# A change to a kernel

A Trainium2 kernel in raw Bass. Each change is traced through the code before it is run; then its result is given, and at the end why.

## The inputs

From the reference program:

~~~python
D_MODEL = 1024
BATCH = 1
SEQ = 512
DEPTH = 1
N_META = 16
D_MIX = 2 * D_MODEL
D_SSD = D_MIX // 2
SSD_HEAD_DIM = 64
SSD_HEADS = D_SSD // SSD_HEAD_DIM
SSD_GROUPS = 2
SSD_HEADS_PER_GROUP = SSD_HEADS // SSD_GROUPS
SSD_STATE = 128
SSD_CONV = 4
SSD_CHUNK = 256
D_XBC = D_SSD + 2 * SSD_GROUPS * SSD_STATE
D_S5 = D_MIX - D_SSD
S5_GROUP_WIDTH = 16
S5_GROUPS = D_S5 // S5_GROUP_WIDTH
S5_STATE = 64
D_FF = 4 * D_MODEL
D_IN_PROJ = D_SSD + D_XBC + SSD_HEADS + D_S5
NORM_EPS = 1e-5
DT_MIN = 0.001
DT_MAX = 0.1
_first_inputs = first_inputs
_narrow_inputs = first_inputs
DEPTH_2 = 2
CTX_LEN = 256
GRID_W = 64
CONV_DIM = 512
CONV_K = 31
NA_HEADS = 8
HEAD_DIM = 64
NA_DIM = NA_HEADS * HEAD_DIM
NA_KH_MAX = 8
NA_KW = 16
ROPE_THETA = 10000.0
FFN_DIM = 2816
FFN_CONV_K = 3
N_BRANCH = 2
EPS = 1e-6
GLU_END = 2 * CONV_DIM
QKV_END = GLU_END + 3 * NA_DIM
IN_DIM = QKV_END + N_BRANCH * D_MODEL
_drawn_inputs = setup_inputs
def setup_inputs(seed=0):
    out = dict(first_inputs(seed))
    for name, value in second_inputs(seed + 1).items():
        if name != "x":
            out[name + "_2"] = value
    return out
def setup_inputs(seed=0):
    import zlib
    import numpy as np
    out = dict(_drawn_inputs(seed))
    spreads = {}
    factors = {'lam_re': 6.675,
     'ctx_2': 2.748,
     'norm1_g_2': 8.0,
     'conv_dw_b_2': 8.0,
     'conv_ln_g_2': 8.0,
     'conv_ln_b_2': 8.0,
     'na_rpb_2': 8.0,
     'norm2_g_2': 6.392,
     'ffn_dw_b_2': 6.896,
     'final_norm_g_2': 2.837}
    for name, (base, spread) in spreads.items():
        noise = np.random.default_rng([zlib.crc32(name.encode()), seed]).standard_normal(out[name].shape)
        drawn = base * np.exp(spread * noise) if base else spread * noise
        out[name] = jnp.asarray(drawn.astype(out[name].dtype))
    for name, factor in factors.items():
        out[name] = (out[name] * factor).astype(out[name].dtype)
    return out
~~~

## The kernel

This version passes the check below. Parts that the changes do not touch are left out, as marked.

~~~python
import itertools
import math
import numpy as np
import concourse.bass as bass
import concourse.mybir as mybir
from concourse.alu_op_type import AluOpType as ALU
F32 = mybir.dt.float32
F32R = mybir.dt.float32r
ACT = mybir.ActivationFunctionType
AX = mybir.AxisListType
P = 128
DM = 1024
NT = DM // P
# ... lines 14 to 25 left out
NPAIR = S5_G // 2
# ... lines 27 to 34 left out
NH, DH = 8, 64
# ... lines 36 to 41 left out
R = 4
# ... lines 43 to 70 left out
CONST = {"ident": 0, "ones": 128, "ones512": 256, "tri": 384, "rot": 512, "cos": 640, "sin": 1152, "keep": 1664}
NCONST = 1664 + NCH * CHUNK
class Steps:
    def __init__(self, sem, names, first=0):
        self.sem, self.names, self.n = sem, names, len(names)
# ... lines 76 to 82 left out
    def past(self, step, i=0, back=0):
        return (i + (self.first + CREDIT - back)) * self.n + self.names.index(step) + 1
def build(nc, A, out, ud, yd, pd):
# ... lines 86 to 96 left out
    wraw = at("wraw", [P, R, 8, P], 0)
    whi = at("whi", [P, R, 8, P], 16 * K, F32R)
    wlo = at("wlo", [P, R, 8, P], 32 * K, F32R)
# ... lines 100 to 107 left out
    O_HH = O_X + 2 * XB
    O_HL = O_HH + 16 * K
    hhi = at("hhi", [P, NT, SEQ], O_HH, F32R)
    h1 = at("h1", [P, NT, SEQ], O_HH)
    hlo = at("hlo", [P, NT, SEQ], O_HL, F32R)
# ... lines 113 to 123 left out
    SC = O_KC + 8 * K
    ps = nc.alloc_psum_tensor("ps", [P, 8, 512], F32)
    ident = cst[:, CONST["ident"]:CONST["ident"] + P]
    ones = cst[:, CONST["ones"]:CONST["ones"] + P]
    ones512 = cst[:, CONST["ones512"]:CONST["ones512"] + P]
# ... lines 129 to 133 left out
    def col(name, k=0):
        return vec[:, bass.ds(VEC[name][0] + k, 1)]
    def colr(name, n, k=0):
        return vec[:, VEC[name][0] + k:VEC[name][0] + k + n]
# ... lines 138 to 140 left out
    unit_done = [sem(f"unit_done{s}") for s in range(R)]
    acc_free = [sem(f"acc_free{s}") for s in range(R)]
# ... lines 143 to 178 left out
    def split_hi(act, g, i=0, rb=0):
# ... lines 180 to 183 left out
        act.wait_ge(unit_done[s], rnd + 1)
        act.activation(whi[:, s], wraw[:, s], ACT.Copy).then_inc(hi_done[s], 1)
    def split_lo(pool, g, i=0, rb=0):
# ... lines 187 to 190 left out
        pool.tensor_tensor(wlo[:, s], wraw[:, s], whi[:, s].bitcast(F32), ALU.subtract).then_inc(lo_done[s], 1)
    def pool_units(pool, U, n, per=4):
# ... lines 193 to 196 left out
    def act_units(act, U, n, per=4):
        def body(i):
            for j in range(per):
                split_hi(act, U + j + R, i, per // R)
        loop(act, min(n, (N_UNITS - R - U) // per), body)
    def parts_of(s, T, wide):
        if not wide:
            return [(s, 0, T)]
        return [(2 * s, 0, T)] if T <= 512 else [(2 * s, 0, HALF), (2 * s + 1, HALF, TM)]
    def hi_split(pe, g, i, rb):
        pe.wait_ge(hi_done[slot(g, i, rb)[0]], split_round(g, i, rb) + 1)
    def lo_split(pe, g, i, rb):
# ... lines 209 to 215 stand in the diff
        def product(w, x, kt, start, stop):
            parts = [(s + R * (kt // 4), 0, T)] if dual else parts_of(s, T, wide)
            for bank, a, b in parts:
                last = pe.matmul(ps[:, bank, 0:b - a], w[:, s, kt], x[:, kt, c0 + a:c0 + b], start=start, stop=stop)
            if more:
                last = second(pe, s, w, more[x is xl], kt, start, stop)
# ... lines 222 to 231 stand in the diff
        for kt in range(nk):
            last = product(wlo, xh, kt, False, kt % 4 == 3 if dual else kt == nk - 1)
        last.then_inc(unit_done[s], 1)
    def second(pe, s, w, part, kt, start, stop):
        return pe.matmul(ps[:, R + s, 0:CTX], w[:, s, kt], part[:, kt], start=start, stop=stop)
    def pe_quad(pe, g, i, rb, xh, xl, T, nk=8, hi=None, lo=None, wide=False, c0=0, more=None, between=None, held=None, early=None):
        tail = nk - 2
        def product(j, w, x, kt, start=False, stop=False):
            s = slot(g + j, i, rb)[0]
            for bank, a, b in parts_of(s, T, wide):
                last = pe.matmul(ps[:, bank, 0:b - a], w[:, s, kt], x[:, kt, c0 + a:c0 + b], start=start, stop=stop)
            if more:
                last = second(pe, s, w, more[x is xl], kt, start, stop)
            return last
        if whole(g):
            for kt in range(tail):
                if hi is not None:
                    hi(pe, kt)
                for j in range(R):
# ... lines 251 to 253 left out
                    product(j, wraw, xh, kt, start=kt == 0)
            if between:
                between()
            for j in range(R):
                for kt in range(tail, nk):
                    if j == 0 and hi is not None:
                        hi(pe, kt)
                    last = product(j, wraw, xh, kt, stop=kt == nk - 1)
                last.then_inc(unit_done[slot(g + j, i, rb)[0]], 1)
# ... lines 263 to 266 left out
        for kt in range(tail):
# ... lines 268 to 272 left out
            for j in units:
                if kt == 0:
                    ready(j)
                product(j, whi, xh, kt, start=kt == 0)
            if lo is not None:
                lo(pe, kt)
            for j in units:
                product(j, whi, xl, kt)
            if kt:
                for j in units:
                    if kt == 1:
                        lo_split(pe, g + j, i, rb)
                    product(j, wlo, xh, kt - 1)
# ... lines 286 to 294 left out
        for j in range(R):
# ... lines 296 to 304 left out
            if slot(g + j)[0] != held:
                last.then_inc(unit_done[slot(g + j, i, rb)[0]], 1)
    def read_out(g, i=0, rb=0, back=0):
        return slot(g, i, rb)[1] + 2 - back
    def all_freed(eng, U):
        for s in range(R):
            eng.wait_ge(acc_free[s], (U - 1 - s) // R + 2 if U > s else 1)
# ... lines 312 to 341 left out
    def norm_act(act, n, T, eps, split=True, shift=None, dst=None, sums=6, one=False):
        norm_root_act(act, n, T, eps, sums)
        if T > 512:
            act.wait_ge(n_row.sem, n_row.past("row", n))
            act.activation(flat(nrs[:, 0:T], T), ps[:, 6:8, 0:HALF], ACT.Copy).then_inc(n_root.sem, 1)
# ... lines 347 to 349 left out
    def norm_root_act(act, n, T, eps, sums=6):
# ... lines 351 to 357 left out
    def norm_hi_act(act, n, kt, T, shift=None, dst=None, one=False):
        act.wait_ge(n_t.sem, n_t.past("t", t_before[n] + kt))
        b = shift(kt) if shift else 0.0
        act.activation((x1 if one else (dst or (xhi, xlo))[0])[:, kt, 0:T], ntt[:, kt % 2, 0:T], ACT.Identity, bias=b).then_inc(n_hi.sem, 1)
    def raw_hi_act(act, n, kt, src, g, dst):
        act.activation(dst[:, kt, 0:SEQ], src(kt), ACT.Copy, scale=g(kt)).then_inc(n_hi.sem, 1)
# ... lines 364 to 368 left out
    def raw_lo_dve(dve, n, kt, src, g, hi, lo):
        dve.wait_ge(n_hi.sem, n_hi.past("hi", hi_before[n] + kt))
        dve.scalar_tensor_tensor(lo[:, kt, 0:SEQ], src(kt), g(kt), hi[:, kt, 0:SEQ].bitcast(F32), ALU.mult, ALU.subtract).then_inc(n_lo.sem, 1)
# ... lines 372 to 374 left out
    def norm_sums_pe(pe, n, T, bank=6):
# ... lines 376 to 387 left out
    def norm_dve(dve, n, src, T, gain, split=True, shift=None, dst=None, one=False):
# ... lines 389 to 409 left out
        for kt in range(NT):
            dve.scalar_tensor_tensor(src(kt), src(kt), gain(kt), r, ALU.mult, ALU.mult).then_inc(n_fin.sem, 1)
        dve.drain()
    def norm_scale_dve(dve, n, src, T, gain, shift=None, dst=None, one=False, also=None):
# ... lines 414 to 420 left out
        for kt in range(NT):
# ... lines 422 to 425 left out
            if not one:
                b = shift(kt) if shift else 0.0
                dve.scalar_tensor_tensor(ylo[:, kt, 0:T], t(kt), b, yhi[:, kt, 0:T].bitcast(F32),
                                         ALU.add, ALU.subtract).then_inc(n_lo.sem, 1)
# ... lines 430 to 447 left out
                    lo=lambda pe, kt: pe.wait_ge(n_lo.sem, n_lo.past("lo", lo_before[NORM[name]] + kt)))
# ... lines 449 to 471 left out
        pe_quad(pe, U_U, 0, 0, xhi, xlo, TM, wide=True, **normed("mix"))
        loop_u(U_U + R, 1, TM)
        pe_unit(pe, U_DT, 0, 0, xhi, xlo, TM, wide=True)
        loop_u(U_XBC, 3, TM)
        loop_u(U_Z, 2, SEQ, N_META)
    def proj_act(act):
        for m in range(NT):
            s, rnd = slot(U_U + m)
            act.wait_ge(unit_done[s], rnd + 2)
            if m >= 2:
                act.wait_ge(s_uw[m % 2], 16 * (m // 2))
            act.activation(uk[:, m % 2].rearrange("p k (a c) -> p a c k", a=2),
                           ps[:, 2 * s:2 * s + 2, 0:HALF].rearrange("p a (c k) -> p a c k", k=LB), ACT.Copy).then_inc(acc_free[s], 1)
            split_hi(act, U_U + m + R)
            act.wait_ge(acc_free[s], read_out(U_U + m))
            act.dma_start(ud[m], uk[:, m % 2].rearrange("p k c -> p (k c)")).then_inc(s_uw[m % 2], 16)
        s, rnd = slot(U_DT)
        act.wait_ge(unit_done[s], rnd + 2)
        act.activation(flat(dtx[:, :], TM), ps[0:16, 2 * s:2 * s + 2, 0:HALF], ACT.Identity, bias=col("dtb")[0:16]).then_inc(acc_free[s], 1)
        act.activation(sp1[:, 0:1], col("alog")[0:16], ACT.Exp).then_inc(s_dta.sem, 1)
# ... lines 492 to 495 left out
        act.activation(dty[:, :], dty[:, :], ACT.Ln, bias=1.0).then_inc(s_dta.sem, 1)
# ... lines 497 to 500 left out
        for m in range(XBC_TILES):
            s, rnd = slot(U_XBC + m)
            act.wait_ge(unit_done[s], rnd + 2)
# ... lines 504 to 506 left out
            act.activation(flat(cac[:, m % 2], TM), acc(s, TM), ACT.Identity, scale=col("cw3", m), bias=col("cb", m)).then_inc(acc_free[s], 1)
# ... lines 508 to 511 left out
        def z_body(i):
            for j in range(4):
                s, rnd = slot(U_Z + j, i, 1)
                act.wait_ge(unit_done[s], rnd + 2)
# ... lines 516 to 518 left out
    def proj_dve(dve):
# ... lines 520 to 536 left out
        for m in range(XBC_TILES):
            j = m % 4
            dve.wait_ge(acc_free[(U_XBC + m) % R], read_out(U_XBC + m))
# ... lines 540 to 574 left out
    def ada_cols(act, a):
        act.wait_ge(f_c.sem, f_c.past("cols", a))
        cols = ps[:, turned_bank(a), 0:24].rearrange("p (j a c) -> p a j c", j=4, a=3)
        act.activation(mod[:, :].rearrange("p l m c -> p (l m c)")[:, 24 * a:24 * a + 24].rearrange("p (a j c) -> p a j c", a=3, j=4),
                       cols, ACT.Copy).then_inc(f_r.sem, 1)
# ... lines 580 to 677 left out
        for kt in range(NT):
# ... lines 679 to 725 left out
    def ssd_keep_act(act, c):
# ... lines 727 to 729 left out
        act.activation(btok[:, :], ps[:, 2, 0:256].rearrange("p (a b) -> p a b", a=2), ACT.Copy).then_inc(d_bt.sem, 1)
# ... lines 731 to 761 left out
        for kt in range(NT):
# ... lines 763 to 784 left out
    def ssd_clamp_dve(dve, c, q):
        dve.wait_ge(d_bc.sem, d_bc.past("bc", 4 * (c - 1) + q))
        dve.tensor_tensor(wd[:, c % 2, heads_of(q)], ps[:, 4 + q % 2].rearrange("p (h l) -> p h l", h=4),
                          adt[:, c, 0, heads_of(q)].unsqueeze(2).to_broadcast([P, 4, CHUNK]), ALU.min).then_inc(d_min.sem, 1)
# ... lines 789 to 794 left out
    def ssd_x_dve(dve, c):
        dve.wait_ge(d_xt.sem, d_xt.past("xt", c))
        last = dve.tensor_tensor(xdt[:, :], ps[:, 0:2].rearrange("p a (h d) -> p (a h) d", d=HEAD),
                                 adt[:, c, 1].unsqueeze(2).to_broadcast([P, 16, HEAD]), ALU.mult)
        if c:
            dve.wait_ge(d_tb.sem, d_tb.past("tb", c))
            dve.tensor_tensor(cbm[:, :], ps[:, 2, 256:512].rearrange("p (a b) -> p a b", a=2),
                              tri.unsqueeze(1).to_broadcast([P, 2, CHUNK]), ALU.mult).then_inc(d_cb.sem, 1)
# ... lines 803 to 817 left out
    def ssd_dve(dve):
# ... lines 819 to 827 left out
        for c in range(1, NCH):
# ... lines 829 to 841 left out
            for g in range(2):
                dve.wait_ge(d_w.sem, d_w.past("w", 2 * (c - 1) + g))
                w = wd[:, c % 2, group(g)]
                dve.tensor_tensor(w, w, cbm[:, g].unsqueeze(1).to_broadcast([P, 8, CHUNK]), ALU.mult).then_inc(d_wm.sem, 1)
# ... lines 846 to 855 left out
        for kt in range(NT):
            raw_lo_dve(dve, NORM["ssd"], kt, ysrc, g1("g_ssd"), hhi, hlo)
    ysrc = lambda kt: Y[:, kt]
    def add_pe(pe, U, n, xh, xl, T, nk=8, hi=None, lo=None, more=None):
        pe_quad(pe, U, 0, 0, xh, xl, T, nk, hi=hi, lo=lo, more=more)
        loop(pe, n - 1, lambda i: [pe_unit(pe, U + R + j, i, 1, xh, xl, T, nk, more=more) for j in range(4)])
    def add_unit_dve(dve, g, i, rb, m, dst, T, gate=None, other=None, r=None):
        s, rnd = slot(g, i, rb)
        dve.wait_ge(unit_done[s], rnd + 2)
# ... lines 865 to 876 left out
    def add_dve(dve, U, n, dst, T, gate=None, other=None):
        loop(dve, n, lambda i: [add_unit_dve(dve, U + j, i, 1, i * 4 + j, dst, T, gate, other) for j in range(4)])
        dve.drain()
    def add_norm_dve(dve, U, n, dst, T, gate=None):
# ... lines 881 to 885 left out
    def add_norm_act(act, U, n, src, T):
        added = lambda e, kt: e.wait_ge(acc_free[(U + kt) % R], read_out(U + kt))
# ... lines 888 to 967 left out
    def s5_sin_act(act):
        act.wait_ge(e_pv.sem, e_pv.past("angle"))
        act.activation(q(SN), q(RR), ACT.Sin)
        act.activation(q(CN), q(Q1), ACT.Sin, bias=col("halfpi"), scale=-1.0).then_inc(e_pa.sem, 1)
# ... lines 972 to 995 left out
    def s5_powers_dve(dve):
# ... lines 997 to 1023 left out
        wide = lambda x: x.unsqueeze(2).to_broadcast([P, NPAIR, 16])
# ... lines 1025 to 1056 left out
            eng.wait_ge(f_l.sem, f_l.past("lo", i - 2))
        eng.dma_start(yf[:, i % 2], yd[i % 2]).then_inc(s_yr[i], 16)
    def s5_tables(dve, i):
# ... lines 1060 to 1062 left out
        def product(o, n, x, w, neg):
            ta, tb, tc, td = (t[:, 0:4 * n * 16].rearrange("p (q k h) -> p q k h", q=4, k=n) for t in (t1, t2, t3, t4))
            xx = tuple(v.unsqueeze(2).to_broadcast([P, 4, n, 16]) for v in x)
            ww = tuple(v.rearrange("p k q -> p q k").unsqueeze(3).to_broadcast([P, 4, n, 16]) for v in w)
            dve.tensor_tensor(ta, xx[0], ww[0], ALU.mult)
            dve.tensor_tensor(tb, xx[1], ww[1], ALU.mult)
            dve.tensor_tensor(tc, xx[0], ww[1], ALU.mult)
            dve.tensor_tensor(td, xx[1], ww[0], ALU.mult)
            dve.drain()
            if neg:
                dve.wait_ge(f_y.sem, f_y.past("y", i, 2))
            dve.tensor_tensor(o[:, 0], ta, tb, ALU.subtract)
            if neg:
                ins = dve.scalar_tensor_tensor(o[:, 1].rearrange("p q k h -> p (q k h)"), tc.rearrange("p q k h -> p (q k h)"),
                                               -1.0, td.rearrange("p q k h -> p (q k h)"), ALU.mult, ALU.subtract)
            else:
                ins = dve.tensor_tensor(o[:, 1], tc, td, ALU.add)
            dve.drain()
            return ins
        product(ba, 8, (s5bar[:, 0, pr], s5bar[:, 1, pr]), (s5pwr[:, 0, :, pr], s5pwr[:, 1, :, pr]), False)
        product(b, 9, (cc5[:, 0, pr], cc5[:, 1, pr]), (s5pw[:, 0, :, pr], s5pw[:, 1, :, pr]), True).then_inc(f_tab.sem, 1)
# ... lines 1084 to 1116 left out
    def s5_lo(dve, i):
        dve.wait_ge(f_h.sem, f_h.past("hi", i))
        dve.tensor_tensor(hlo[:, i], yf[:, i % 2], hhi[:, i].bitcast(F32), ALU.subtract).then_inc(f_l.sem, 1)
# ... lines 1120 to 1179 left out
    def s5_pe(pe):
# ... lines 1181 to 1183 left out
        pe.wait_ge(acc_free[g % R], read_out(g))
# ... lines 1185 to 1188 left out
        for i in range(NT):
            a = ADA_SSD + ADA_HEAD + 8 * i
            more = lambda b, e: ada_pe(pe, a + b, a + e) if i + 1 < NT else None
# ... lines 1192 to 1209 left out
    def s5_bat_act(act, i):
        b = head_bank(i)
        act.wait_ge(f_hd.sem, f_hd.past("bat", i))
        act.activation(bat[:, :], ps[:, b:b + 2].rearrange("p r (q m) -> p r q m", q=4), ACT.Copy).then_inc(f_a.sem, 1)
# ... lines 1214 to 1227 left out
    def s5_hi(act, i):
        act.wait_ge(s_yr[i], 16)
        act.activation(hhi[:, i], yf[:, i % 2], ACT.Copy).then_inc(f_h.sem, 1)
# ... lines 1231 to 1266 left out
    def glu_act(act):
        act.wait_ge(f_l.sem, f_l.past("lo", NT - 1))
        n = NORM["s5"]
        out_done = lambda e, kt: e.wait_ge(acc_free[(U_GLU + 2 * kt) % R], read_out(U_GLU + 2 * kt))
        src = lambda kt: s5o[:, kt]
        for m in range(NT):
# ... lines 1273 to 1275 left out
            act.wait_ge(unit_done[s], rnd + 2)
            act.wait_ge(acc_free[g % R], read_out(g, 0, 0, 1))
            act.activation(sgl[:, m % 2], ps[:, s, :], ACT.Sigmoid, bias=col("b_glu", m + 8)).then_inc(acc_free[s], 1)
# ... lines 1279 to 1287 left out
    def glu_dve(dve):
        n, src = NORM["s5"], lambda kt: s5o[:, kt]
        for m in range(NT):
            g = U_GLU + 2 * m
            s, rnd = slot(g)
            dve.wait_ge(unit_done[s], rnd + 2)
            dve.wait_ge(acc_free[(g + 1) % R], read_out(g + 1))
# ... lines 1295 to 1304 left out
    def out2_act(act):
        n = NORM["mlp"]
        added = lambda e, kt: e.wait_ge(acc_free[(U_OUT2 + kt) % R], read_out(U_OUT2 + kt))
# ... lines 1308 to 1312 left out
        act.wait_ge(unit_done[s], rnd + 2)
        for kt in range(NT):
# ... lines 1315 to 1326 left out
        for kt in range(NT):
# ... lines 1328 to 1330 left out
    def raw_pe(pe, U, n, xh, xl, sums, late=None):
        pe_quad(pe, U, 0, 0, xh, xl, SEQ, early=sums, between=lambda: norm_rows_pe(pe, NORM[n], SEQ), **normed(n))
# ... lines 1333 to 1344 left out
    m_v, m_h, m_l = steps("mlp_square", "v"), steps("mlp_hi", "hi"), steps("mlp_lo", "lo")
    rv = at("rv", [P, 2, SEQ], SC + 4 * K)
    def mlp_pe(pe):
        n = NORM["mlp"]
        def chunk(c, b, last=False):
# ... lines 1350 to 1355 left out
            pe_quad(pe, U_FF + 16 * b + 8, c, 4, hhi, hlo, SEQ, hi=lambda pe, kt: pe.wait_ge(m_h.sem, m_h.past("hi", c * 8 + (8 * b + kt))),
                    lo=lambda pe, kt: pe.wait_ge(m_l.sem, m_l.past("lo", c * 8 + (8 * b + kt))))
# ... lines 1358 to 1364 left out
    def mlp_act(act, context):
        act.dma_start(resc[:, :], A["ctxT"]).then_inc(s_c, 16)
        first = NORM["c0a"]
        def chunk(c):
            for m in range(8):
                act.wait_ge(acc_free[(U_FF + m) % R], read_out(U_FF + m, c, 4))
                act.wait_ge(m_l.sem, m_l.past("lo", c * 8 + m, 2))
                act.activation(rv[:, m % 2], rl[:, m % 2], ACT.Square).then_inc(m_v.sem, 1)
                split_hi(act, U_FF + m + R, c, 4)
                act.wait_ge(m_v.sem, m_v.past("v", c * 8 + m))
                act.activation(hhi[:, m], rv[:, m % 2], ACT.Copy).then_inc(m_h.sem, 1)
# ... lines 1376 to 1385 left out
        for kt in range(NT):
            norm_hi_act(act, first, kt, CTX, context.modv(0), one=True)
        for m in range(NT):
            norm_square(act, NORM["final1"], m, lambda kt: res[:, kt], SEQ,
                        lambda e, kt: e.wait_ge(acc_free[(N_B1 - 8 + kt) % R], read_out(N_B1 - 8 + kt)))
        norm_root_act(act, NORM["final1"], SEQ, "eps5")
    def mlp_dve(dve, context):
        first = NORM["c0a"]
        r = raw_row_dve(dve, NORM["mlp"])
        def scaled(c, m):
            s, rnd = slot(U_FF + m, c, 4)
            dve.wait_ge(unit_done[s], rnd + 2)
            dve.wait_ge(m_v.sem, m_v.past("v", c * 8 + m, 2))
            dve.scalar_tensor_tensor(rl[:, m % 2], ps[:, s, :], 0.0, r, ALU.max, ALU.mult).then_inc(acc_free[s], 1)
        def chunk(c):
            scaled(c, 0)
            for m in range(8):
                if m + 1 < 8:
                    scaled(c, m + 1)
                dve.wait_ge(m_h.sem, m_h.past("hi", c * 8 + m))
                dve.tensor_tensor(hlo[:, m], rv[:, m % 2], hhi[:, m].bitcast(F32), ALU.subtract).then_inc(m_l.sem, 1)
# ... lines 1407 to 1419 left out
        norm_scale_dve(dve, first, context.src, CTX, context.gain(0), context.modv(0), one=True)
# ... lines 1421 to 1436 left out
    lst = at("lst", [P, 2, 4], SC + 48 * K + 832)
    ub = at("ub", [P, 4, SEQ + 2 * PADT], SC + 32 * K)
    co = at("co", [P, 4, SEQ], O_HL)
    cn = at("cn", [P, 4, SEQ], SC + 32 * K)
    gs = at("gs", [P, 2, SEQ], O_HH + 8 * K)
    mhi = at("mhi", [P, NT, SEQ], SC, F32R)
    m1 = at("m1", [P, NT, SEQ], SC)
    mlo = at("mlo", [P, NT, SEQ], SC + 16 * K, F32R)
    gt = at("gt", [P, 2 * NT, SEQ], SC)
    mv = at("mv", [P, 2, SEQ], SC + 40 * K)
# ... lines 1447 to 1457 left out
    lsq = at("lsq", [P, 4, SEQ], SC + 40 * K)
    lmu = at("lmu", [P, SEQ], O_HH)
# ... lines 1460 to 1514 left out
    def context_values_pe(pe, p):
        for j in range(4):
            pe.wait_ge(acc_free[(p.U + 4 + j) % R], read_out(p.U + 4 + j))
# ... lines 1518 to 1521 left out
    def kv_act(act, p, then):
        n = then.norm(0)
        for kt in range(NT):
            norm_square(act, n, kt, then.src, then.T, SUMS[then.key + "a"])
        norm_root_act(act, n, then.T, "eps6")
        for j in range(4):
            s, rnd = slot(p.U + j)
            act.wait_ge(unit_done[s], rnd + 2)
            act.activation(kctx[:, j], ps[:, s, 0:p.T], ACT.Copy).then_inc(acc_free[s], 1)
            split_hi(act, p.U + j + R)
        for j in range(4):
            g = p.U + 4 + j
            s, rnd = slot(g)
            act.wait_ge(unit_done[s], rnd + 2)
            act.activation(gv[:, j], ps[:, s, 0:p.T], ACT.Copy).then_inc(acc_free[s], 1)
# ... lines 1537 to 1541 left out
        for kt in range(NT):
# ... lines 1543 to 1564 left out
    def pe_filler(pe, p, g):
# ... lines 1566 to 1568 left out
        pe.wait_ge(acc_free[(g - 2) % R], read_out(g - 2))
        o = ps[:, s % 2, 0:p.T]
        if p.one:
            for kt in range(NT):
                last = pe.matmul(o, wraw[:, s, kt], x1[:, kt, 0:p.T], start=kt == 0, stop=kt == NT - 1)
            last.then_inc(unit_done[s], 1)
            return
        for kt in range(NT):
# ... lines 1577 to 1579 left out
        for kt in range(NT):
            last = pe.matmul(o, wlo[:, s, kt], xhi[:, kt, 0:p.T], start=False, stop=kt == NT - 1)
        last.then_inc(unit_done[s], 1)
    def pe_post(pe, p, g):
# ... lines 1584 to 1587 left out
        pe.wait_ge(acc_free[g % R], read_out(g))
# ... lines 1589 to 1595 left out
    def keys_ready(pe, p, h):
        if p.lat:
            pe.wait_ge(p.x_v.sem, p.x_v.past("done", 3 * h + 1))
        else:
            for g in (p.U + 8 + 3 * h, p.U + 9 + 3 * h):
                pe.wait_ge(acc_free[g % R], read_out(g))
# ... lines 1602 to 1626 left out
    def values_pe(pe, p, n):
# ... lines 1628 to 1630 left out
        if j == 0:
            pe.wait_ge(p.x_v.sem, p.x_v.past("done", 3 * hp + 2 if p.lat else hp))
            if hp and p.one:
                pe.wait_ge(p.o_a.sem, p.o_a.past("hi", hp - 1))
            elif hp:
                pe.wait_ge(p.o_v.sem, p.o_v.past("lo", hp - 1))
# ... lines 1637 to 1645 left out
    def whole_of(p, x):
        return {id(xhi): x1, id(hhi): h1, id(mhi): m1}[id(x)] if p.one else x
    def mix_pe(pe, p):
        xh = whole_of(p, xhi)
        if p.one:
            pe_quad(pe, p.U, 0, 0, xh, xlo, p.T, between=lambda: norm_sums_pe(pe, NORM["final1"], SEQ), **normed(p.key + "a"))
            norm_rows_pe(pe, NORM["final1"], SEQ)
        elif p.l == 0:
            normed(p.key + "a")["hi"](pe, NT - 1)
            normed(p.key + "a")["lo"](pe, NT - 1)
            for j in range(R):
                pe_unit(pe, p.U + j, 0, 0, xh, xlo, p.T)
        else:
            pe_quad(pe, p.U, 0, 0, xh, xlo, p.T, **normed(p.key + "a"))
        for j in range(4):
            pe_unit(pe, p.U + R + j, 0, 0, xh, xlo, p.T)
# ... lines 1662 to 1664 left out
        for g in range(p.U + 8, p.U + 8 + PRE):
            if g < p.U + 10:
                all_freed(pe, g)
# ... lines 1668 to 1678 left out
            for g in fillers(p, n) if n < p.N else [p.U + 28 + n - p.N]:
                pe_filler(pe, p, g)
                if held:
                    pe_post(pe, p, held)
                held = g
        all_freed(pe, p.U + 30)
        if p.one:
            pe.wait_ge(p.o_a.sem, p.o_a.past("hi", 3))
        else:
# ... lines 1688 to 1694 stand in the diff
        a = ps[:, s % 2 if g < p.U + 30 else s, 0:p.T]
        act.wait_ge(unit_done[s], rnd + 2)
        if k == "gate":
            if h % 4 == 0:
                act.wait_ge(p.a_pv.sem, p.a_pv.past("values", h // 4 * p.nj + p.nj - 1))
            act.activation(gt[:, h, 0:p.T], a, ACT.Sigmoid).then_inc(acc_free[s], 1)
        elif k == "v":
            if h:
                act.wait_ge(p.x_v.sem, p.x_v.past("done", 3 * h - 1 if p.lat else h - 1))
            act.activation(bycol(vraw[:, 0:p.T]) if p.lat else vraw[:, 0:p.T], grid(a) if p.lat else a, ACT.Copy).then_inc(acc_free[s], 1)
        elif p.lat:
# ... lines 1706 to 1708 left out
            act.activation(raw[:, i], a, ACT.Copy, scale=DH ** -0.5 if k == "q" else 1.0).then_inc(acc_free[s], 1)
        else:
            o = heads[h][0][:, 0:p.T] if k == "q" else kctx[:, h]
            act.activation(o, a, ACT.Copy, scale=DH ** -0.5 if k == "q" else 1.0).then_inc(acc_free[s], 1)
        split_hi(act, g + R)
    def copied_act(act, p, n):
        act.wait_ge(p.a_turn.sem, p.a_turn.past("turned", n))
        act.wait_ge(p.a_pv.sem, p.a_pv.past("values", n, 1))
        act.activation(pT[:, :, 0:p.W], ps[:, 6:8, 0:p.W], ACT.Copy).then_inc(p.a_pt.sem, 1)
    def exps_act(act, p, n):
# ... lines 1719 to 1723 left out
        for h in range(2):
            c = 2 * (n % 2) + h
            ins = act.activation(pex[:, h, 0:p.W], ps[:, 4 + h, 0:p.W], ACT.Exp, bias=sm[:, 0, c:c + 1], accum_out=sm[:, 1, c:c + 1])
        ins.then_inc(p.a_exp.sem, 1)
    def scale_act(act, p, n):
        c = 2 * (n % 2)
        act.wait_ge(p.a_rec.sem, p.a_rec.past("rec", n))
        for h in range(2):
            x = pex[:, h, 0:p.W]
            ins = act.activation(x, x, ACT.Copy, scale=sm[:, 2, c + h:c + h + 1])
        ins.then_inc(p.a_sc.sem, 1)
    def out_hi_act(act, p, hp):
        src, o = ps[:, 2, 0:p.T], whole_of(p, hhi)[:, 4 + hp, 0:p.T]
        act.wait_ge(p.a_pv.sem, p.a_pv.past("values", hp * p.nj + p.nj - 1))
        act.activation(grid(o) if p.lat else o, bycol(src) if p.lat else src, ACT.Copy).then_inc(p.o_a.sem, 1)
# ... lines 1739 to 1741 left out
    def mix_act(act, p):
        T = p.T
        for m in range(4):
# ... lines 1745 to 1747 left out
            act.wait_ge(unit_done[s], rnd + 2)
            act.wait_ge(acc_free[g % R], read_out(g, 0, 0, 1))
# ... lines 1750 to 1754 left out
        act.wait_ge(acc_free[(p.U + 6) % R], read_out(p.U + 6))
# ... lines 1756 to 1769 left out
                now = [p.U + 28 + n - p.N]
            if out_due(p, n) is not None:
                out_hi_act(act, p, out_due(p, n))
            for g in now[:-1]:
                evac_act(act, p, g)
            late = now[-1:]
        for g in range(p.U + 29, p.U + 36):
            evac_act(act, p, g)
        for m in range(4):
# ... lines 1779 to 1785 stand in the diff
                act.activation(h1[:, m, 0:T], lsq[:, m, 0:T], ACT.Silu, bias=colr(f"lnb{p.l}", 1, m)).then_inc(p.c_h.sem, 1)
                continue
            act.activation(cn[:, m, 0:T], lsq[:, m, 0:T], ACT.Silu, bias=colr(f"lnb{p.l}", 1, m))
            act.drain()
            act.activation(hhi[:, m, 0:T], cn[:, m, 0:T], ACT.Copy).then_inc(p.c_h.sem, 1)
    def post_dve(dve, p, i):
        h, k = divmod(i, 3) if p.lat else (i, 2)
        qT, kT, vT = heads[h]
        dve.wait_ge(p.x_p.sem, p.x_p.past("post", i))
# ... lines 1795 to 1837 left out
    def out_lo_dve(dve, p, hp):
        src, o, h = ps[:, 2, 0:p.T], hlo[:, 4 + hp, 0:p.T], hhi[:, 4 + hp, 0:p.T].bitcast(F32)
# ... lines 1840 to 1842 left out
        dve.tensor_tensor(o, src, h, ALU.subtract).then_inc(p.o_v.sem, 1)
    def conv_taps(dve, p, ks, tiles=(2, 3)):
        for k in ks:
            for m in tiles:
                o = co[:, m, 0:p.T]
                dve.scalar_tensor_tensor(o, ub[:, m, k:k + p.T], colr(f"dw{p.l}", 1, k * 4 + m), o, ALU.mult, ALU.add)
            dve.drain()
    def mix_dve(dve, p):
        T, l = p.T, p.l
        dve.memset(ub[:, :, 0:PADT], 0.0)
        dve.memset(ub[:, :, PADT + T:2 * PADT + T], 0.0)
        for m in range(4):
            g = p.U + 2 * m
            s, rnd = slot(g)
            dve.wait_ge(unit_done[s], rnd + 2)
            dve.wait_ge(acc_free[(g + 1) % R], read_out(g + 1))
# ... lines 1859 to 1862 left out
        if p.one:
            norm_in_place_dve(dve, NORM["final1"], rsrc, SEQ, g1("g_final"))
        for m in (2, 3):
            dve.tensor_scalar(co[:, m, 0:T], ub[:, m, 0:T], colr(f"dw{l}", 1, m), colr(f"dwb{l}", 1, m), ALU.mult, ALU.add)
# ... lines 1867 to 1874 left out
        for n in range(p.N + 2):
# ... lines 1876 to 1880 left out
            if out_due(p, n) is not None and not p.one:
# ... lines 1882 to 1884 left out
        some(KTAP)
        dve.wait_ge(p.a_pv.sem, p.a_pv.past("values", p.N - 1))
        dve.wait_ge(p.c_g.sem, p.c_g.past("conv", p.taps - 2))
        conv_taps(dve, p, range(p.taps, KTAP), (0, 1))
        a = lmu[:, 0:T]
        dve.tensor_tensor(a, co[:, 0, 0:T], co[:, 1, 0:T], ALU.add)
        for m in (2, 3):
            dve.drain()
            ins = dve.tensor_tensor(a, a, co[:, m, 0:T], ALU.add)
# ... lines 1894 to 1900 stand in the diff
            dve.drain()
            dve.wait_ge(p.c_a.sem, p.c_a.past(f"sq{m}"))
            ins = dve.tensor_tensor(a, a, lsq[:, m, 0:T], ALU.add)
        ins.then_inc(p.c_v.sem, 1)
        dve.wait_ge(p.c_a.sem, p.c_a.past("root"))
# ... lines 1906 to 1927 stand in the diff
        for g in range(p.U, p.U + 8):
            split_lo(pool, g + R)
        pool.wait_ge(acc_free[(p.U + 6) % R], read_out(p.U + 6))
        for m in range(2):
            pool.tensor_scalar(co[:, m, 0:T], ub[:, m, 0:T], colr(f"dw{l}", 1, m), colr(f"dwb{l}", 1, m), ALU.mult, ALU.add)
        for k in range(1, p.taps):
            if p.U + 11 + k < p.U + 40:
                split_lo(pool, p.U + 11 + k)
            for m in range(2):
                o = co[:, m, 0:T]
                pool.drain()
                pool.tensor_tensor(ct[:, 0:T], ub[:, m, k:k + T], colr(f"dw{l}", 1, k * 4 + m).to_broadcast([P, T]), ALU.mult)
                pool.drain()
                ins = pool.tensor_tensor(o, o, ct[:, 0:T], ALU.add)
            ins.then_inc(p.c_g.sem, 1)
        pool.drain()
        for g in range(p.U + 11 + p.taps, p.U + 40):
# ... lines 1945 to 1957 stand in the diff
                    product(g, wraw, hh, kt, start=kt == 4, stop=kt == 7)
                return
            hi_split(pe, g, 0, 0)
# ... lines 1961 to 1996 stand in the diff
                norm_square(act, then.norm(0), kt, then.src, then.T, lambda e, kt: e.wait_ge(n_fin.sem, n_fin.past("fin", NT - 1)))
            return
        split_hi(act, p.U + 36 + R)
        for m in range(NT):
# ... lines 2001 to 2026 stand in the diff
            lo(NT - 1)
    def ffn_units(p):
        U = p.U + 52
        for t0, n in CHUNKS2:
            yield U, U + 2 * n, t0, n
            U += 2 * n + 8
    def ffn_pe(pe, p, q):
        for U, D, t0, n in ffn_units(p):
            up = U if t0 else U + R
            more = (xchi, xclo) if q else None
            if not t0 and q:
                pe_quad(pe, U, 0, 0, xhi, xlo, p.T, held=3, **normed(p.key + "b"))
                first_context_pe(pe, U, q, 3).then_inc(unit_done[3], 1)
            elif not t0:
                pe_quad(pe, U, 0, 0, xhi, xlo, p.T, **normed(p.key + "b"))
            loop(pe, (D - up) // R, lambda i: [pe_unit(pe, up + j, i, 1, xhi, xlo, p.T, more=more) for j in range(4)])
            ready = dict(hi=lambda pe, kt: pe.wait_ge(p.f_h.sem, p.f_h.past("hi", t0 + kt)),
                         lo=lambda pe, kt: pe.wait_ge(p.f_v.sem, p.f_v.past("lo", t0 + kt)))
            if q:
                add_pe(pe, D, 2, h2hi, h2lo, p.T, n, more=(h2hi[:, :, SEQ:], h2lo[:, :, SEQ:]), **ready)
            else:
                add_pe(pe, D, 2, hhi, hlo, p.T, n, **ready)
    def first_context_pe(pe, U, q, s):
# ... lines 2050 to 2056 left out
        for kt in range(NT):
            second(pe, s, whi, xchi, kt, kt == 0, False)
            second(pe, s, wlo, xchi, kt, False, False)
            last = second(pe, s, whi, xclo, kt, False, kt == NT - 1)
        return last
    def out_latent_pe(pe, p, q):
        pe_quad(pe, p.U + 44, 0, 0, mhi, mlo, p.T, hi=lambda pe, kt: pe.wait_ge(p.m_h.sem, p.m_h.past("hi", kt)),
                lo=lambda pe, kt: pe.wait_ge(p.m_l.sem, p.m_l.past("lo", kt)))
        norm_sums_pe(pe, q.norm(1), q.T)
        for j in range(R):
            pe_unit(pe, p.U + 48 + j, 0, 0, mhi, mlo, p.T)
            if j == 0:
                norm_rows_pe(pe, q.norm(1), q.T)
        U = p.U + 52
# ... lines 2071 to 2076 left out
    def out_latent_act(act, p, q):
        for kt in range(NT):
            norm_square(act, q.norm(1), kt, q.src, q.T, SUMS["c0b"])
        norm_root_act(act, q.norm(1), q.T, "eps6")
        for m in range(R):
            split_hi(act, p.U + 44 + m + R)
        for kt in range(NT):
            norm_hi_act(act, q.norm(1), kt, q.T, q.modv(3), (xchi, xclo))
        added = lambda e, kt: e.wait_ge(acc_free[(p.U + 44 + kt) % R], read_out(p.U + 44 + kt))
# ... lines 2086 to 2091 left out
        for kt in range(NT):
# ... lines 2093 to 2103 left out
    def ffn_act(act, p, q):
        T, l = p.T, p.l
        W = T + CTX if q else T
        f, gated, h = (f2, g2, h2hi) if q else (fa, fs[:, :, 1], hhi)
        for U, D, t0, n in ffn_units(p):
            def hi(m):
                act.wait_ge(p.f_v.sem, p.f_v.past("h", t0 + m))
                act.activation(h[:, m, 0:W], gated[:, m % 2, 0:W], ACT.Copy).then_inc(p.f_h.sem, 1)
            for m in range(n):
                t, j = t0 + m, m % 2
                for k, name in enumerate("ag"):
                    g = U + 2 * m + k
                    s, rnd = slot(g)
                    act.wait_ge(unit_done[s], rnd + 2)
# ... lines 2118 to 2125 left out
                act.wait_ge(acc_free[(U + 2 * m + 1) % R], read_out(U + 2 * m + 1))
# ... lines 2127 to 2135 left out
    def ffn_dve(dve, p, q):
        T, l = p.T, p.l
        W = T + CTX if q else T
        f, gated, h, hl = (f2, g2, h2hi, h2lo) if q else (fa, fs[:, :, 1], hhi, hlo)
        for U, D, t0, n in ffn_units(p):
            def gate(m):
# ... lines 2142 to 2147 left out
                dve.tensor_tensor(hl[:, m, 0:W], gated[:, j, 0:W], h[:, m, 0:W].bitcast(F32), ALU.subtract).then_inc(p.f_v.sem, 1)
# ... lines 2149 to 2174 left out
    SUMS = {"c0b": lambda e, kt: e.wait_ge(acc_free[(N_B1 + N_WHOLE - 8 + kt) % R], read_out(N_B1 + N_WHOLE - 8 + kt)),
            "c1a": lambda e, kt: e.wait_ge(acc_free[(U_KV - 8 + kt) % R], read_out(U_KV - 8 + kt)),
            "l1a": lambda e, kt: e.wait_ge(acc_free[(U_KV - 8 + kt) % R], read_out(U_KV - 8 + kt))}
# ... lines 2178 to 2180 left out
        for kt in range(NT):
# ... lines 2182 to 2187 left out
        add = lambda m: add_unit_dve(dve, p.U + 44 + m, 0, 0, m, p.res, p.T, p.modv(2))
        for m in range(R):
            add(m)
        norm_scale_dve(dve, n, then.src, then.T, then.gain(0), then.modv(0), also=lambda kt: add(R + kt // 2) if kt % 2 else None)
# ... lines 2192 to 2206 left out
    with nc.Block() as setup:
        @setup.gpsimd
        def _(pool):
            for s in every_steps:
                s.credit(pool)
            for s in range(R):
                pool.nop().then_inc(unit_done[s], 1)
                pool.nop().then_inc(acc_free[s], 1)
    with nc.Block() as block:
        @block.sync
        def _(sp):
# ... lines 2218 to 2220 left out
            def load(g, row, i=0, rb=0):
                s = g % R
                if whole(g - R):
                    sp.wait_ge(unit_done[s], slot(g, i, rb)[1] + 1)
                elif g >= R:
                    sp.wait_ge(lo_done[s], freed_round(g, i, rb))
                sp.dma_start(wraw[:, s], A["stream"][row]).then_inc(landed[s], 16)
# ... lines 2228 to 2240 left out
            def unit_worked(sp, g):
                s, rnd = slot(g)
                sp.wait_ge(unit_done[s], rnd + 2)
            def load_ada(u):
                s, rnd = ada_slot(u)
                if u < ADA_RAW:
                    sp.wait_ge(lo_done[s], rnd)
                    sp.dma_start(wraw[:, s], A["w_ada"][u]).then_inc(landed[s], 16)
# ... lines 2249 to 2258 left out
            sp.wait_ge(n_lo.sem, n_lo.past("lo", 2 * NT - 1))
# ... lines 2260 to 2292 left out
        def _(pe):
# ... lines 2294 to 2300 left out
            add_pe(pe, U_GLU, 4, hhi, hlo, SEQ, hi=lambda pe, kt: pe.wait_ge(f_h.sem, f_h.past("hi", kt)),
                   lo=lambda pe, kt: pe.wait_ge(f_l.sem, f_l.past("lo", kt)))
            raw_pe(pe, U_OUT2, "s5", xhi, xlo, lambda: norm_sums_pe(pe, NORM["s5"], SEQ))
            mlp_pe(pe)
            for p in passes:
# ... lines 2306 to 2311 left out
                if p.one:
                    pe_quad(pe, p.U + 44, 0, 0, m1, mlo, p.T, hi=lambda pe, kt: pe.wait_ge(p.m_w.sem, p.m_w.past("w", kt)))
# ... lines 2314 to 2319 left out
                else:
                    add_pe(pe, p.U + 44, 2, mhi, mlo, p.T, hi=lambda pe, kt: pe.wait_ge(p.m_h.sem, p.m_h.past("hi", kt)),
                           lo=lambda pe, kt: pe.wait_ge(p.m_l.sem, p.m_l.past("lo", kt)))
# ... lines 2323 to 2326 left out
        def _(act):
# ... lines 2328 to 2337 left out
            act.activation(cs[:, :], colr("c", 16).rearrange("p (k c) -> p k c", c=2), ACT.Silu).then_inc(s_cs, 1)
# ... lines 2339 to 2435 left out
def consts():
# ... lines 2437 to 2449 left out
    half = DH // 2
# ... lines 2451 to 2465 left out
def unit_stream(a):
# ... lines 2467 to 2493 left out
    for l in range(2):
# ... lines 2495 to 2501 left out
        co, na = tiles(a["w_conv_out_2"][l]), tiles(a["w_na_out_2"][l])
# ... lines 2503 to 2552 left out
    for m, (lo, hi) in MIX.items():
# ... lines 2554 to 2594 left out
~~~

## The check

Each version is built for the chip and then run in the instruction-level simulator with its race detector on. The run must end, and the outputs must be finite and agree with the reference within bounds. A version can fail by a data race, a semaphore race, a deadlock, NaN or inf, wrong values, a read of memory that it has not written, or a refusal by the build. The simulator fills memory that was never written with NaN and refuses most reads of bytes that still belong to an earlier tile. The race detector takes semaphore waits and drains, with what follows from them, as order. Queue order serves between TensorE's matmuls and transposes, except in the row-tile case below; on another engine it does not order a compute instruction's write after an earlier compute instruction's read, whatever the distance. It also counts as data races, when nothing orders them, two engines on one PSUM bank and 32-partition quadrant, reads included; two matmuls from different row tiles of one tiling mode into one bank and quadrant; and two Pool instructions in which different Q7 cores both read or both write the same 16 partitions, the cores being counted from each operand's start partition. A wait on an engine's compute instruction covers its earlier compute instructions. Most reads of SBUF or PSUM bytes last written under another tensor's name are refused, padding included.

## Change 1, to the kernel above

~~~diff
--- before.py
+++ after.py
@@ -209,7 +209,7 @@
         pe.wait_ge(lo_done[slot(g, i, rb)[0]], freed_round(g, i, rb) + 1)
     def here(pe, g, i, rb):
         pe.wait_ge(landed[slot(g, i, rb)[0]], (raw_round(g, i, rb) + 1) * 16)
-    def pe_unit(pe, g, i, rb, xh, xl, T, nk=8, dual=False, wide=False, c0=0, more=None):
+    def pe_unit(pe, g, i, rb, xh, xl, T, nk=8, dual=False, wide=False, c0=0, more=None, half=None):
         s, rnd = slot(g, i, rb)
         (here if whole(g) else hi_split)(pe, g, i, rb)
         pe.wait_ge(acc_free[s], rnd + 1)
@@ -222,10 +222,14 @@
             return last
         if whole(g):
             for kt in range(nk):
+                if half and kt == 4:
+                    half()
                 last = product(wraw, xh, kt, kt % 4 == 0 if dual else kt == 0, kt % 4 == 3 if dual else kt == nk - 1)
             last.then_inc(unit_done[s], 1)
             return
         for kt in range(nk):
+            if half and kt == 4:
+                half()
             product(whi, xh, kt, kt % 4 == 0 if dual else kt == 0, False)
             product(whi, xl, kt, False, False)
         lo_split(pe, g, i, rb)
@@ -1688,7 +1692,6 @@
             pe.wait_ge(p.o_v.sem, p.o_v.past("lo", 3))
         for g in range(p.U + 30, p.U + 36):
             pe_unit(pe, g, 0, 0, xh, xlo, p.T)
-        conv_mean_pe(pe, p)
     def evac_act(act, p, g):
         s, rnd = slot(g)
         k, h = kind(p, g)
@@ -1779,7 +1782,7 @@
             act.wait_ge(p.c_v.sem, p.c_v.past(f"cen{m}"))
             act.activation(lsq[:, m, 0:T], cn[:, m, 0:T], ACT.Square).then_inc(p.c_a.sem, 1)
         act.wait_ge(p.c_p.sem, p.c_p.past("var"))
-        act.activation(lst[:, 0, 0:T // P], ps[:, 7, 0:T // P], ACT.Sqrt, bias=col("eps6")).then_inc(p.c_a.sem, 1)
+        act.activation(lst[:, 0, 0:T // P], ps[:, p.U % R, 0:T // P], ACT.Sqrt, bias=col("eps6")).then_inc(p.c_a.sem, 1)
         for m in range(4):
             act.wait_ge(p.c_n.sem, p.c_n.past("n", m))
             if p.one:
@@ -1894,7 +1897,7 @@
         ins.then_inc(p.c_v.sem, 1)
         dve.wait_ge(p.c_p.sem, p.c_p.past("mu"))
         for m in range(4):
-            dve.tensor_tensor(cn[:, m, 0:T], co[:, m, 0:T], ps[:, 7, 0:T], ALU.subtract).then_inc(p.c_v.sem, 1)
+            dve.tensor_tensor(cn[:, m, 0:T], co[:, m, 0:T], ps[:, p.U % R, 0:T], ALU.subtract).then_inc(p.c_v.sem, 1)
         dve.wait_ge(p.c_a.sem, p.c_a.past("sq1"))
         dve.tensor_tensor(a, lsq[:, 0, 0:T], lsq[:, 1, 0:T], ALU.add)
         for m in (2, 3):
@@ -1906,22 +1909,22 @@
         dve.reciprocal(lst[:, 1, 0:T // P], lst[:, 0, 0:T // P]).then_inc(p.c_r.sem, 1)
         dve.wait_ge(p.c_p.sem, p.c_p.past("row"))
         for m in range(4):
-            dve.scalar_tensor_tensor(lsq[:, m, 0:T], cn[:, m, 0:T], colr(f"lng{l}", 1, m), ps[:, 7, 0:T], ALU.mult, ALU.mult).then_inc(p.c_n.sem, 1)
+            dve.scalar_tensor_tensor(lsq[:, m, 0:T], cn[:, m, 0:T], colr(f"lng{l}", 1, m), ps[:, p.U % R, 0:T], ALU.mult, ALU.mult).then_inc(p.c_n.sem, 1)
         for m in range(0 if p.one else 4):
             dve.wait_ge(p.c_h.sem, p.c_h.past("hi", m))
             dve.tensor_tensor(hlo[:, m, 0:T], cn[:, m, 0:T], hhi[:, m, 0:T].bitcast(F32), ALU.subtract).then_inc(p.c_lo.sem, 1)
     def conv_mean_pe(pe, p):
         pe.wait_ge(p.c_v.sem, p.c_v.past("acc"))
-        pe.matmul(ps[:, 7, 0:p.T], ones512, lmu[:, 0:p.T], start=True, stop=True).then_inc(p.c_p.sem, 1)
+        pe.matmul(ps[:, p.U % R, 0:p.T], ones512, lmu[:, 0:p.T], start=True, stop=True).then_inc(p.c_p.sem, 1)
     def conv_var_pe(pe, p):
         pe.wait_ge(p.c_v.sem, p.c_v.past("t"))
         for j in range(p.T // P):
-            last = pe.matmul(ps[:, 7, j:j + 1], lmu[:, j * P:(j + 1) * P], ones512[:, 0:1], start=True, stop=True)
+            last = pe.matmul(ps[:, p.U % R, j:j + 1], lmu[:, j * P:(j + 1) * P], ones512[:, 0:1], start=True, stop=True)
         last.then_inc(p.c_p.sem, 1)
     def conv_row_pe(pe, p):
         pe.wait_ge(p.c_r.sem, p.c_r.past("rec"))
         for j in range(p.T // P):
-            last = pe.matmul(ps[:, 7, j * P:(j + 1) * P], lst[:, 1, j:j + 1].to_broadcast([P, P]), ident, start=True, stop=True)
+            last = pe.matmul(ps[:, p.U % R, j * P:(j + 1) * P], lst[:, 1, j:j + 1].to_broadcast([P, P]), ident, start=True, stop=True)
         last.then_inc(p.c_p.sem, 1)
     def mix_pool(pool, p):
         T, l = p.T, p.l
@@ -1945,13 +1948,11 @@
             split_lo(pool, g)
     def merge_pe(pe, p):
         M = p.U + 36
-        all_freed(pe, M)
-        pe.wait_ge(p.c_v.sem, p.c_v.past("cen3"))
+        hh = whole_of(p, hhi)
         def product(g, w, x, kt, start=False, stop=False):
             s = g % R
             return pe.matmul(ps[:, s + R * (kt // 4), 0:p.T], w[:, s, kt], x[:, kt, 0:p.T], start=start, stop=stop)
-        hh = whole_of(p, hhi)
-        def attention_part(g):
+        def attention_hi(g):
             if p.one:
                 here(pe, g, 0, 0)
                 for kt in range(4, 8):
@@ -1961,36 +1962,71 @@
             for kt in range(4, 8):
                 product(g, whi, hhi, kt, start=kt == 4)
                 product(g, whi, hlo, kt)
+        def attention_lo(g):
+            if p.one:
+                return
             lo_split(pe, g, 0, 0)
             for kt in range(4, 8):
                 product(g, wlo, hhi, kt, stop=kt == 7)
-        attention_part(M)
-        attention_part(M + 1)
+        attention_hi(M)
+        pe.wait_ge(acc_free[M % R], read_out(M - R))
+        conv_mean_pe(pe, p)
+        attention_lo(M)
+        attention_hi(M + 1)
+        attention_lo(M + 1)
+        attention_hi(M + 2)
+        attention_lo(M + 2)
         conv_var_pe(pe, p)
+        attention_hi(M + 3)
         conv_row_pe(pe, p)
-        pe.wait_ge(p.c_n.sem, p.c_n.past("n", 3))
-        attention_part(M + 2)
-        attention_part(M + 3)
+        attention_lo(M + 3)
+        def hi_part(j, kt):
+            if p.one:
+                return product(M + j, wraw, hh, kt, start=kt == 0, stop=kt == 3)
+            product(M + j, whi, hhi, kt, start=kt == 0)
+            return product(M + j, wlo, hhi, kt)
+        def lo_part(j, kt):
+            return product(M + j, whi, hlo, kt, stop=kt == 3)
+        def counted(j, last):
+            last.then_inc(unit_done[(M + j) % R], 1)
+        all_freed(pe, M)
         for kt in range(4):
             pe.wait_ge(p.c_h.sem, p.c_h.past("hi", kt))
+            for j in range(1, R):
+                last = hi_part(j, kt)
+                if p.one and kt == 3:
+                    counted(j, last)
+            if kt == 2:
+                pe.wait_ge(p.c_n.sem, p.c_n.past("n", 3))
+                hi_part(0, 0)
+                hi_part(0, 1)
+            if kt >= 2:
+                last = hi_part(0, kt)
+                if p.one and kt == 3:
+                    counted(0, last)
+            if kt and not p.one:
+                pe.wait_ge(p.c_lo.sem, p.c_lo.past("lo", kt - 1))
+                for j in range(1, R):
+                    lo_part(j, kt - 1)
+        if not p.one:
+            pe.wait_ge(p.c_lo.sem, p.c_lo.past("lo", 3))
+            for kt in range(4):
+                last = lo_part(0, kt)
+            counted(0, last)
+            for j in range(1, R):
+                counted(j, lo_part(j, 3))
+        def summed(m):
             if p.one:
-                for j in range(R):
-                    last = product(M + j, wraw, hh, kt, start=kt == 0, stop=kt == 3)
-                    if kt == 3:
-                        last.then_inc(unit_done[(M + j) % R], 1)
-                continue
-            for j in range(R):
-                product(M + j, whi, hhi, kt, start=kt == 0)
-                product(M + j, wlo, hhi, kt)
-            pe.wait_ge(p.c_lo.sem, p.c_lo.past("lo", kt))
-            for j in range(R):
-                last = product(M + j, whi, hlo, kt, stop=kt == 3)
-                if kt == 3:
-                    last.then_inc(unit_done[(M + j) % R], 1)
+                pe.wait_ge(p.m_w.sem, p.m_w.past("w", m))
+            else:
+                pe.wait_ge(p.m_v.sem, p.m_v.past("v", m))
         for j in range(4):
-            pe_unit(pe, M + R + j, 0, 0, hh, hlo, p.T, dual=True)
+            pe_unit(pe, M + R + j, 0, 0, hh, hlo, p.T, dual=True, half=lambda: summed(j))
         if p.one:
+            summed(R + 2)
             norm_sums_pe(pe, NORM["l0a"], SEQ)
+    def merged(p, m):
+        return mv[:, m % 2, 0:p.T] if m < R else ps[:, R + (p.U + m) % R, 0:p.T]
     def merge_act(act, p, then=None):
         if p.one:
             for kt in range(NT):
@@ -2001,26 +2037,26 @@
             if m + 1 < NT:
                 split_hi(act, p.U + 37 + m + R)
             act.wait_ge(p.m_v.sem, p.m_v.past("v", m))
-            act.activation(mhi[:, m, 0:p.T], mv[:, m % 2, 0:p.T], ACT.Copy).then_inc(p.m_h.sem, 1)
+            act.activation(mhi[:, m, 0:p.T], merged(p, m), ACT.Copy).then_inc(p.m_h.sem, 1)
     def merge_dve(dve, p, then=None):
         T = p.T
         all_freed(dve, p.U + 36)
         def lo(m):
             dve.wait_ge(p.m_h.sem, p.m_h.past("hi", m))
-            dve.tensor_tensor(mlo[:, m, 0:T], mv[:, m % 2, 0:T], mhi[:, m, 0:T].bitcast(F32), ALU.subtract).then_inc(p.m_l.sem, 1)
+            dve.tensor_tensor(mlo[:, m, 0:T], merged(p, m), mhi[:, m, 0:T].bitcast(F32), ALU.subtract).then_inc(p.m_l.sem, 1)
         for m in range(NT):
             s, rnd = slot(p.U + 36 + m)
             if p.one:
                 norm_add(dve, then.norm(0), m, then.T)
             dve.wait_ge(unit_done[s], rnd + 2)
-            gc, ga = gt[:, m, 0:T], gt[:, m + NT, 0:T]
-            dve.tensor_tensor(gc, ps[:, s, 0:T], gc, ALU.mult)
-            dve.tensor_tensor(ga, ps[:, s + R, 0:T], ga, ALU.mult).then_inc(acc_free[s], 1)
+            gc, ga = gt[:, m, 0:T], ps[:, s + R, 0:T]
+            dve.tensor_tensor(gc, ps[:, s, 0:T], gc, ALU.mult).then_inc(acc_free[s], 1)
+            dve.tensor_tensor(ga, ga, gt[:, m + NT, 0:T], ALU.mult)
             dve.drain()
             if p.one:
-                dve.tensor_tensor(m1[:, m, 0:T], gc, ga, ALU.add).then_inc(p.m_w.sem, 1)
+                dve.tensor_tensor(m1[:, m, 0:T], ga, gc, ALU.add).then_inc(p.m_w.sem, 1)
                 continue
-            dve.tensor_tensor(mv[:, m % 2, 0:T], gc, ga, ALU.add).then_inc(p.m_v.sem, 1)
+            dve.tensor_tensor(merged(p, m), ga, gc, ALU.add).then_inc(p.m_v.sem, 1)
             if m:
                 lo(m - 1)
         if not p.one:
~~~

### Trace

1. The hunks, in order.
   - `pe_unit` gains `half`, called before `kt == 4` in the whole and the split branch.
   - `mix_pe` loses `conv_mean_pe(pe, p)` at its end.
   - The convolution's mean, variance and row matmuls, with their ACT and DVE readers, move from bank 7 to bank `p.U % R`.
   - `merge_pe` loses its opening `all_freed(pe, M)` and `cen3` wait. Attention splits into hi and lo parts, the conv matmuls sit between them, and the kt 0-3 half is reordered with slot 0 of the quad late. The dual units wait `summed(j)` at kt 4, and `summed(R + 2)` precedes `norm_sums_pe`.
   - `merged` places sums m ≥ 4 in PSUM bank `R + (p.U + m) % R`, read by `merge_act` and `lo`.
   - `merge_dve` increments `acc_free` on the first product and writes `ga` in place in bank s+R.

2. Is bank `p.U % R` free when the mean is written? M = p.U + 36, so M has slot `p.U % R`, and p.U + 32 was that low bank's last unit. The PE waits `acc_free[M % R], read_out(M - R)`, that is rnd + 2 for p.U + 32, where the preset gives 1 and each evacuation one more. ACT evacuates U+29 to U+35 in order, so earlier filler reads on ACT are covered too. ACT then reads U+33 to U+35 from the three other low banks. Bank and quadrant are not shared.

3. Can attention write banks 4-7 before `all_freed(pe, M)`? Those banks held scores (`ps[:, 4 + h]`, read by the exp) and turned probabilities (`ps[:, 6:8]`, read by `copied_act`). Each read precedes the values matmuls through exp, scale, turn and copy. `mix_pe` waits `hi` 3, or `lo` 3, before U+30, and `out_hi_act` itself waits the last `values`. Units U+30 to U+35 are not dual and use banks 0-3. The removed `cen3` wait protected bank 7 from the subtraction's reads, which now use `p.U % R`. The order holds.

4. Conv chain inside its new bank. `conv_var_pe` waits `t`; DVE adds `t` after all four `cen` reads and the squares. `conv_row_pe` waits `rec`; DVE reaches the reciprocal only after ACT's `root`, whose Sqrt read the bank. The four `n` reads follow `row`. The quad's low product for j = 0 first writes this bank at kt = 2, directly after waiting `n` 3. For j = 1..3 the low banks are written after `all_freed(pe, M)`. So the late j = 0 is what replaces the old global `n` 3 wait.

5. Do the accumulations stay complete? Non-one j = 0: kt 2 issues hi parts 0, 1, 2, kt 3 issues 3, then lo parts 0-3 with stop at 3. For j = 1..3: hi parts 0-3, lo parts 0, 1, 2 inside the loop and 3 at the end. Each slot is counted once. For `p.one`, j = 1..3 count at kt 3 and j = 0 after its kt 3. Starts occur once per bank, at kt 0 low and kt 4 high. `attention_lo` has waited `lo_split` for all four slots before any `wlo` in `hi_part`. The values are the same sums in another order.

6. Operands before their writes? Attention uses tiles 4-7 of `hhi` or `h1` and `hlo`, finished by step 3's waits. `lmu` occupies tile 0 of the O_HH region (2 KiB), and `co` tiles 0-3 of O_HL, so neither meets tiles 4-7. Weights: `evac_act(U+32+j)` ends with `split_hi(M+j)`, before ACT's conv squares; Pool's final loop splits lo up to U+39. DVE's `acc` needs Pool's taps, and these need nothing that PE issues after the mean.

7. Does the early `acc_free` expose bank s+R? At m = 0 DVE releases s after `gc` has read the low bank, while `ga` still reads and writes s+R. PE unit M+4 runs kt 0-3 into s only; before kt 4 it waits `summed(0)`, which is `m_v` 0 or `m_w` 0, on the add after the drain. The lambda runs within its own iteration, so j is current. For j = 3 it waits `v` 3 in the same way.

8. Can those waits form a cycle? `v` 0 needs only M done. `v` 3 needs `lo(1)`, hence `m_h` 1; ACT's m = 1 splits U+42, which waits M+2 done, already counted. ACT's m = 3 splits U+44, waiting M+4, which needs `v` 0. m = 4, 5, 6 wait M+5, M+6, M+7, which need `v` 1, 2, 3; `v` 2 needs `m_h` 0 only. Every edge points backwards. In the `p.one` pass `w` j adds `norm_add(j)`, fed by ACT squares that wait on `n_fin`, not these units.

9. New PSUM operands. Each DVE instruction has one PSUM tensor: `ps` with `gt`, `ga` with `gc`, `merged` with `mhi`. The Trainium skill's PSUM page allows at most one PSUM tensor input and requires 4-byte writes; all are fp32 here. Drain separates both products from the add. ACT's read of `merged(m)` follows `v` m, and DVE's `lo(m)` follows `m_h` m, while in between DVE works in bank m+1. The two engines therefore do not meet on one bank.

10. Do the SBUF aliases hold? `gt[:, m]` shares bytes with `mhi[:, m]` and `gt[:, m + NT]` with `mlo[:, m]`. Tile m+8 of `gt` is now only read, before `lo(m)` overwrites it. `mhi` m is written after `v` m. `mv` slot 0 is rewritten at m = 2 after `lo(0)` ran at m = 1 and a drain followed; m ≥ 4 never touches `mv`.

11. Who next overwrites banks 4-7 while m ≥ 4 sums live there? The U+44 quads use low banks. In the non-one case `out_latent_pe` reaches `norm_sums_pe` on bank 6 after waiting `lo` for all kt, which closes all `merged` reads. In `add_pe`, the residual and hence its squares depend on every mhi and mlo tile.

12. In `p.one`, `summed(R + 2)` waits m = 6. If p.U % 4 is 0, bank 6 belongs to m = 6 and is closed; 2 or 1 gives m = 4 or 5, earlier. Only 3 would give m = 7. p.U's definition and the body of `norm_sums_pe` are left out. The FFN loops advance by multiples of four. No printed line shows remainder 3. The lines after the U+44 quad for `p.one` are also left out.

13. Weighing: the riskiest new access is PE's kt 4 write to bank s+R after the early release, closed by `half=lambda: summed(j)`. The next is slot 0's low bank, closed by the `n` 3 wait. The remaining doubt is hidden users of banks 4-7 that leaned on `acc_free`. The forecast is that the version passes.

Verdict before the run: it passes the check (chance of passing: 80 in 100).

### Result

The version passed the check. It also gave the right result on a Trainium2 chip.

## Why change 1 passed

A near version failed with a data race:

~~~text
PsumBankConflict: PSUM bank conflict (core 0): PE WRITE(ps) and the earlier Activation READ(ps) both use PSUM bank 4, partitions 0-31, and nothing orders them: the earlier instruction is Activation instruction #1003 and engine PE is only synchronized with Activation instructions through #998.
Prior Instruction I-15565 : ACT Activation wait:S[merge_v]>=9 out=[dt.float32r@mhi_155_set+2048:[[4096, 128], [1, 512]]] in=[dt.float32@ps_set+2048:[[4096, 128], [1, 512]], 0, 1, 0] func=ActivationFunctionType.Copy  update:S[merge_h]++1
[cut]
~~~

From that version to this one:

~~~diff
--- before.py
+++ after.py
@@ -2027,5 +2027,5 @@
             norm_sums_pe(pe, NORM["l0a"], SEQ)
     def merged(p, m):
-        return mv[:, m % 2, 0:p.T] if m < R else ps[:, R + m % R, 0:p.T]
+        return mv[:, m % 2, 0:p.T] if m < R else ps[:, R + (p.U + m) % R, 0:p.T]
     def merge_act(act, p, then=None):
         if p.one:
~~~

The easiest place to break is the PSUM home of sums m ≥ 4. Unit M+m, with M = p.U + 36, accumulates its second half in bank `s + R`. Since 36 is a multiple of 4, `R + (p.U + m) % R` is that same bank. PE writes it at kt 4 only after `half=lambda: summed(j)`, and no later merge unit uses it, so the ACT and DVE readers have it to themselves.

The near version returned `R + m % R`. The two forms agree when `p.U % R` is 0, so in the failing pass it is not. The message shows ACT reading ps+2048 (bank 4) into mhi+2048 (tile 4): the copy of m = 4. There bank 4 belongs to m = 5, 6 or 7, whose unit waits only for sum 1, 2 or 3. PE could therefore write bank 4 with nothing ordering it after ACT's copy. That this unit is the PE write is likely; the message does not name it.

The deciding rule is in the PSUM page and the message: two engines on one bank and quadrant need an order, reads included. Releasing `acc_free` at the first product adds no hazard, because the kt 4 wait guards the high bank.

The trace in hindsight. The forecast was right. Step 7 decided it: the early release exposes only the low bank until `summed(j)`. Steps 9 and 11 take the bank of `merged(m)` as the unit's own without computing that `(p.U + m) % R` equals the slot of p.U + 36 + m; that equality is what the near version lacked. Step 9 also leaves out `lo(m - 1)`, which DVE runs between `v` m and `m_h` m, in another bank or `mv`.

Step 12 rested on left-out lines and a guess about `p.U`; the near run shows a nonzero remainder in at least one split pass, while the `p.one` remainder stays unprinted. The result settles its doubt and step 13's hidden users of banks 4-7 for the check, and the chip gave right values.

To carry over. When a change parks a result in the PSUM bank its unit accumulated in, compute that bank from the unit's full index, base included, and check that no other unit's matmul can write it before the last reader on another engine.
